# A change to a kernel

A Trainium2 kernel in Tile. Each change is traced through the code before it is run; then its result is given, and at the end why.

## The inputs

From the reference program:

~~~python
D_MODEL = 1024
BATCH = 1
SEQ = 256
DEPTH = 2
CHUNK = 64
Q_BLOCK = 128
N_A_LAYERS = DEPTH // 2
N_B_LAYERS = DEPTH - N_A_LAYERS
DIFF_HEADS = 8
DIFF_HEAD_DIM = D_MODEL // (2 * DIFF_HEADS)
DIFF_V_DIM = 2 * DIFF_HEAD_DIM
SB_HEADS = 16
SB_HEAD_DIM = D_MODEL // SB_HEADS
PEER_HEADS = 8
PEER_N_KEYS = 128
PEER_N_EXPERTS = PEER_N_KEYS * PEER_N_KEYS
PEER_TOPK = 16
PEER_QUERY_DIM = 128
PEER_HALF = PEER_QUERY_DIM // 2
PEER_TOKEN_BLOCK = 128
ROPE_THETA = 10000.0
LN_EPS = 1e-5
RMS_EPS = 1e-5
DEEPNORM_ALPHA = (2.0 * DEPTH) ** 0.25
DEEPNORM_BETA = (8.0 * DEPTH) ** -0.25
DEPTH_2 = 1
N_HEADS = 8
HEAD_DIM = D_MODEL // N_HEADS
ATTN_WIDTH = N_HEADS * HEAD_DIM
ROT_DIM = HEAD_DIM // 4
ROPE_THETA_2 = 500000.0
MOBA_BLOCK = 256
MOBA_TOPK = 3
Q_CHUNK = 32
LRU_WIDTH = D_MODEL
LRU_BLOCKS = 4
LRU_BLOCK_WIDTH = LRU_WIDTH // LRU_BLOCKS
CONV_WIDTH = 4
LRU_C = 8.0
D_FF = 4 * D_MODEL
NORM_EPS = 1e-6
MASK_VALUE = -1e30
_drawn_inputs = setup_inputs
def setup_inputs(seed=0):
    out = dict(first_inputs(seed))
    for name, value in second_inputs(seed + 1).items():
        if name != "x":
            out[name + "_2"] = value
    return out
def setup_inputs(seed=0):
    import zlib
    import numpy as np
    out = dict(_drawn_inputs(seed))
    spreads = {}
    factors = {'subln_g_a': 3.643, 'conv_b_2': 2.686, 'b_rg_a_2': 49.081, 'b_rg_i_2': 23.731}
    for name, (base, spread) in spreads.items():
        noise = np.random.default_rng([zlib.crc32(name.encode()), seed]).standard_normal(out[name].shape)
        drawn = base * np.exp(spread * noise) if base else spread * noise
        out[name] = jnp.asarray(drawn.astype(out[name].dtype))
    for name, factor in factors.items():
        out[name] = (out[name] * factor).astype(out[name].dtype)
    return out
~~~

## The kernel

This version passes the check below. Parts that the changes do not touch are left out, as marked.

~~~python
import math
from contextlib import ExitStack
import numpy as np
import concourse.bass as bass
import concourse.tile as tile
from concourse import mybir
F32 = mybir.dt.float32
F32R = mybir.dt.float32r
F16 = mybir.dt.float16
U16 = mybir.dt.uint16
I32 = mybir.dt.int32
AF = mybir.ActivationFunctionType
ALU = mybir.AluOpType
AX = mybir.AxisListType
P = 128
D = 1024
T = 256
NB = 2
KD = D // P
ALPHA = (2.0 * 2) ** 0.25
NEG = -1e30
LOWEST = -3.4028234663852886e38
GSCALE = 2.0 ** 14
NJ = 4
PARTS = 3
DEFER = 6
ROUTE_US = 1.25
GROUP_US = 1.65
GSPLIT = 112
class Stream:
    def __init__(self, nc, raw, parts, srcs, ahead, split_ahead):
        self.nc, self.raw, self.parts, self.srcs = nc, raw, parts, srcs
        self.ahead, self.split_ahead = ahead, split_ahead
        self.loaded, self.cut, self.used = [], [], 0
        self.own, self.extra = {}, 0
    def load(self, upto):
        while len(self.loaded) < min(upto, len(self.srcs)):
            i = len(self.loaded)
            t = self.raw.tile([P, 1024], F32, tag="raw", name=f"raw{i}")
            self.nc.sync.dma_start(t, self.srcs[i])
            self.loaded.append(t)
    def split(self, upto, oldest):
        while len(self.cut) < min(upto, len(self.srcs)):
# ... lines 44 to 52 left out
            hi = pool.tile([P, 1024], F32R, tag="hi" + n, name=f"hi{i}")
            lo = pool.tile([P, 1024], F32R, tag="lo" + n, name=f"lo{i}")
            self.nc.scalar.copy(hi, raw)
            self.nc.vector.tensor_sub(lo, raw, hi)
            self.loaded[i] = None
            self.cut.append((hi, lo))
    def next(self):
        i = self.used
        self.used += 1
        self.load(i + 1 + self.ahead)
        self.split(i + 1 + self.split_ahead + self.extra, i)
        got = self.cut[i]
        self.cut[i] = None
        return got
    def keep(self, first, count, pool):
        for i in range(self.used + first, self.used + first + count):
            assert i >= len(self.cut)
            self.own[i] = pool
class Background:
    def __init__(self):
        self.live, self.owed, self.taken, self.budget = [], {}, 0, 0.0
    def add(self, gen):
        self.live.append(gen)
    def two_banks(self):
        while self.taken == 2:
            yield
        self.taken += 1
# ... lines 80 to 95 left out
    def drain(self):
        while self.live:
            self.tick()
class Kernel:
    def __init__(self, tc, ctx, a):
# ... lines 101 to 103 left out
        self.const = ctx.enter_context(tc.tile_pool(name="const", bufs=1))
        self.psp = ctx.enter_context(tc.tile_pool(name="psp", bufs=1, space=bass.MemoryType.PSUM))
        self.dram = ctx.enter_context(tc.tile_pool(name="dram", bufs=1, space=bass.MemoryType.DRAM))
        raw = ctx.enter_context(tc.tile_pool(name="raw", bufs=4))
        parts = ctx.enter_context(tc.tile_pool(name="parts", bufs=PARTS))
# ... lines 109 to 111 left out
        self.xh = c.tile([P, KD, T], F32R, tag="xh", name="xh")
        self.xl = c.tile([P, KD, T], F32R, tag="xl", name="xl")
        self.passed = []
        self.jd = c.tile([P, NB, D], F32, tag="jd", name="jd")
        self.eps = {}
        for eps in (1e-5, 1e-6):
            self.eps[eps] = c.tile([P, 1], F32, tag=f"eps{eps}", name=f"eps{eps}")
            self.nc.gpsimd.memset(self.eps[eps], eps)
        self.ident = c.tile([P, P], F32, tag="ident", name="ident")
        self.nc.sync.dma_start(self.ident, a["c_ident"])
    def ps(self, tag):
        self.n += 1
        return self.psp.tile([P, 512], F32, tag=tag, name=f"ps_{tag}{self.n}", bufs={"acc": 4, "h": 2, "m": 2}[tag])
    def mm3(self, out, lh, ll, rh, rl, start, stop):
        mm = self.nc.tensor.matmul
        mm(out, lh, rh, start=start, stop=False)
        mm(out, lh, rl, start=False, stop=False)
        mm(out, ll, rh, start=False, stop=stop)
    def part(self, hi, lo, src):
        self.nc.scalar.copy(hi, src)
        self.nc.vector.tensor_sub(lo, src, hi)
    def proj_t(self, xh, xl, banks="h"):
        hi, lo = self.st.next()
        hi = hi.rearrange("p (k n) -> p k n", k=KD)
        lo = lo.rearrange("p (k n) -> p k n", k=KD)
        o = self.ps(banks)[:, :T]
        for k in range(KD):
            rh, rl = (x[k // 2][:, k % 2] if isinstance(x, tuple) else x[:, k] for x in (xh, xl))
            self.mm3(o, hi[:, k], lo[:, k], rh, rl, k == 0, k == KD - 1)
        return o
    def mm_n(self, acc, xh, xl, hi, lo, start, stop):
        mm = self.nc.tensor.matmul
        for x, w, a, b in ((xh, hi, start, False), (xh, lo, False, False), (xl, hi, False, stop)):
            for half in range(2):
                mm(acc[half], x, w[:, half * 512 : half * 512 + 512], start=a, stop=b)
    def proj_n(self, xh, xl, count, pool, defer, ready=None):
        self.st.keep(count - defer, defer, pool)
        acc, held = None, []
# ... lines 150 to 153 left out
                acc = [[self.ps("acc") for _ in range(2)] for _ in range(NB)]
# ... lines 155 to 168 left out
    def proj_half(self, xh, xl, dst, banks="h"):
        acc = [self.ps(banks) for _ in range(NB)]
        mm = self.nc.tensor.matmul
        for j in range(4):
            hi, lo = self.st.next()
# ... lines 174 to 181 left out
        for b in range(NB):
            self.nc.scalar.copy(dst[:, b], acc[b])
        self.bg.tick()
    def junction(self, first):
        ctx = ExitStack()
        jp = ctx.enter_context(self.tc.tile_pool(name=f"j{self.n}", bufs=1, side="right", reuse_waits="tile"))
        self.n += 1
        self.st.keep(first, NJ, jp)
        return ctx
    def half_pass(self, b, tiles):
        acc = self.ps("h")
# ... lines 193 to 202 left out
        if b:
            for i, ps in enumerate(self.passed):
                self.nc.scalar.copy(self.jd[:, i, :512], ps)
            self.passed = []
    def rsqrt(self, pool, out, v, eps, scale=1.0):
        nc = self.nc
        x, y, z = (pool.tile([P, 1], F32, tag=f"rs_{c}", name=f"rs{c}{self.n}", bufs=2) for c in "xyz")
        self.n += 1
        nc.scalar.activation(y, v, AF.Ln, scale=scale, bias=self.eps[eps])
        nc.scalar.activation(y, y, AF.Exp, scale=-0.5)
        nc.vector.tensor_scalar(x, v, scale, eps, ALU.mult, ALU.add)
        yield
        nc.vector.scalar_tensor_tensor(z, y, y, x, ALU.mult, ALU.mult)
        nc.vector.tensor_scalar(z, z, -0.5, 1.5, ALU.mult, ALU.add)
        nc.vector.tensor_tensor(out, y, z, ALU.mult)
        yield
    def bcast(self, pool, src, tag):
        t = pool.tile([P, D], F32, tag=tag, name=f"{tag}{self.n}")
        self.n += 1
        self.nc.sync.dma_start(t, src.unsqueeze(0).to_broadcast([P, D]))
        return t
    def gains(self, pool, tag, *srcs, late=None):
        t = pool.tile([P, len(srcs), D], F32, tag=tag, name=f"gains{self.n}")
        self.n += 1
        for i, src in enumerate(srcs):
            load = lambda i=i, src=src: self.nc.sync.dma_start(t[:, i], src.unsqueeze(0).to_broadcast([P, D]))
            if late is None:
                load()
            else:
                late.append(load)
        return [t[:, i] for i in range(len(srcs))]
    def transposed(self, b, h, src, dst=None):
        ps = self.ps("m")
        for j in range(4):
            k = h * 4 + j
            self.nc.tensor.transpose(ps[:, j * P : j * P + P], src[:, k * P : k * P + P], self.ident)
        v = ps.rearrange("p (k t) -> p k t", k=4)
        sl = (slice(None), slice(h * 4, h * 4 + 4), slice(b * P, b * P + P))
        xh, xl = dst or (self.xh, self.xl)
        self.part(xh[sl], xl[sl], v)
    def norm(self, pool, b, acc, x, g, beta):
        nc = self.nc
        y = pool.tile([P, D], F32, tag="ln_y", name=f"lny{self.n}", bufs=2)
        st = pool.tile([P, 2, 6], F32, tag="ln_s", name=f"lns{self.n}", bufs=2)
        mv = pool.tile([P, 2], F32, tag="ln_m", name=f"lnm{self.n}", bufs=2)
        r = pool.tile([P, 1], F32, tag="ln_r", name=f"lnr{self.n}", bufs=2)
# ... lines 249 to 264 left out
    def layer_norm(self, pool, acc, x, g, beta, after=None):
        tiles = []
# ... lines 267 to 297 left out
            out += [a["w_rg2"][half], a["w_rg2"][2 + half]]
        out += [w[8 + j] for j in range(8)] + [a["w_ba2"][j] for j in range(8)] + [a["w_bl2"][j] for j in range(8)]
        out += [a["w_out2"][j] for j in range(8)] + [a["w_up2"][j] for j in range(32)] + [a["w_down2"][j] for j in range(32)]
        return out
    def plan_peer(self, layer):
        a = self.a
        return [x[layer, i] for x, n in ((a["peer_w_q"], 8), (a["peer_u"], P), (a["peer_v"], P)) for i in range(n)]
    def layer0(self, pool_x):
        nc, tc, a = self.nc, self.tc, self.a
        with ExitStack() as ctx:
            one = ctx.enter_context(tc.tile_pool(name="l0", bufs=1))
            tctx = ctx.enter_context(ExitStack())
            two = tctx.enter_context(tc.tile_pool(name="l0b", bufs=2))
            nc.scalar.preload_act_table_set("natural_log_exp_and_others")
            xt = one.tile([P, KD, T], F32, tag="xt", name="xt0")
            for i in range(4):
                nc.scalar.dma_start(xt[:, 2 * i : 2 * i + 2], a["xT"][:, 2 * i : 2 * i + 2])
                if i < 2:
                    self.st.load(i + 1)
            for i in range(4):
                sl = (slice(None), slice(2 * i, 2 * i + 2))
                self.part(self.xh[sl], self.xl[sl], xt[sl])
                if i < 2:
                    self.st.split(i + 1, 0)
            cos = one.tile([P, T], F32, tag="cos", name="cos0")
            sin = one.tile([P, T], F32, tag="sin", name="sin0")
            nc.sync.dma_start(cos, a["c_cos"])
            nc.sync.dma_start(sin, a["c_sin"])
            ones = one.tile([P, P], F32, tag="ones", name="ones0")
            nc.gpsimd.memset(ones, 1.0 / P)
            lp = one.tile([P, 4, 64], F32, tag="lp", name="lp0")
            nc.sync.dma_start(lp.rearrange("p a b -> p (a b)"), a["lam"].unsqueeze(0).to_broadcast([P, 256]))
            gcol = one.tile([P, 1], F32, tag="gcol", name="gcol0")
            nc.sync.dma_start(gcol, a["subln"])
            nc.vector.tensor_scalar(gcol, gcol, 0.8, None, ALU.mult)
            lprod = one.tile([P, 2, 64], F32, tag="lprod", name="lprod0")
            ls = one.tile([P, 2], F32, tag="ls", name="ls0")
            lam = one.tile([P, 1], F32, tag="lamc", name="lam0")
            nc.vector.tensor_tensor(lprod, lp[:, 0:4:2], lp[:, 1:4:2], ALU.mult)
            nc.vector.tensor_reduce(ls, lprod, AX.X, ALU.add)
            nc.scalar.activation(ls, ls, AF.Exp)
            nc.vector.tensor_tensor(lam, ls[:, 0:1], ls[:, 1:2], ALU.subtract)
            nc.vector.tensor_scalar(lam, lam, 0.8 - 0.6 * math.exp(0.0), None, ALU.add)
            x = pool_x.tile([P, NB, D], F32, tag="x", name="x0")
            oh = one.tile([P, KD, T], F32R, tag="oh", name="oh0")
            ol = one.tile([P, KD, T], F32R, tag="ol", name="ol0")
            v = self.jd
            halves, past, done = set(), set(), set()
            def rope(o, n):
                z = two.tile([P, T], F32, tag="z", name=f"z{n}")
                sw = two.tile([P, T], F32, tag="sw", name=f"sw{n}", bufs=4)
                mc = two.tile([P, T], F32, tag="mc", name=f"mc{n}", bufs=4)
                r = two.tile([P, T], F32, tag="rr", name=f"rr{n}", bufs=4)
                nc.scalar.copy(z, o)
                nc.vector.tensor_tensor(mc, o, cos, ALU.mult)
                for q in range(4):
                    to, src = slice(32 * q, 32 * q + 32), slice(32 * (q ^ 1), 32 * (q ^ 1) + 32)
                    nc.gpsimd.tensor_tensor(sw[to], z[src], sin[src], ALU.mult)
                yield
                nc.vector.tensor_tensor(r, mc, sw, ALU.add)
                yield r
            def scores(q, k):
                s = [self.ps("acc") for _ in range(2)]
                for qb in range(NB):
                    for m in range(2):
                        rows = slice(64 * m, 64 * m + 64)
                        nc.tensor.matmul(
                            s[m][:, P * qb : P * qb + P * (qb + 1)],
                            q[rows, qb * P : qb * P + P],
                            k[rows, : P * (qb + 1)],
                            start=True,
                            stop=True,
                            tile_position=(64 * m, 0),
                        )
                return s
            def head(h, s):
                blocks = (slice(0, P), slice(P, 3 * P))
                p = two.tile([P, 2, 3 * P], F32, tag="p", name=f"p{h}", bufs=3)
                aa = two.tile([P, 3, P], F32, tag="aa", name=f"aa{h}", bufs=3)
                mx = two.tile([P, 2, 2], F32, tag="mx", name=f"mx{h}", bufs=4)
                sm = two.tile([P, 2, 2], F32, tag="sm", name=f"sm{h}", bufs=4)
                for m in range(2):
                    late = s[m][:64, 64:448].rearrange("p (a b) -> p a b", b=64)[:, 0:5:4]
                    nc.vector.memset(late, NEG)
                    for qb in range(NB):
                        nc.vector.tensor_reduce(mx[:, qb, m : m + 1], s[m][:, blocks[qb]], AX.X, ALU.max)
                nc.vector.tensor_scalar(mx, mx, -0.125, None, ALU.mult)
                yield
                for m in range(2):
                    for qb in range(NB):
                        nc.scalar.activation(
                            p[:, m, blocks[qb]],
                            s[m][:, blocks[qb]],
                            AF.Exp,
                            bias=mx[:, qb, m : m + 1],
                            scale=0.125,
                            accum_out=sm[:, qb, m : m + 1],
                        )
                past.add(h)
                yield
                nc.vector.reciprocal(sm, sm)
                nc.vector.tensor_scalar(sm[:, :, 1], sm[:, :, 1], lam, None, ALU.mult)
                af = aa.rearrange("p a b -> p (a b)")
                for qb in range(NB):
                    c = blocks[qb]
                    nc.vector.tensor_scalar(p[:, 1, c], p[:, 1, c], sm[:, qb, 1:2], None, ALU.mult)
                    nc.vector.scalar_tensor_tensor(af[:, c], p[:, 0, c], sm[:, qb, 0:1], p[:, 1, c], ALU.mult, ALU.subtract)
                yield
                yield from self.bg.two_banks()
                at = self.ps("m")
                for i in range(3):
                    nc.tensor.transpose(at[:, i * P : i * P + P], aa[:, i], self.ident)
                yield
                ast = two.tile([P, 3 * P], F32, tag="ast", name=f"ast{h}", bufs=6)
                nc.scalar.copy(ast, at[:, : 3 * P])
                yield
                while h // 4 not in halves:
                    yield
                yield from self.bg.two_banks()
                o = self.ps("m")[:, :T]
                dv = slice(h * P, h * P + P)
                nc.tensor.matmul(o, v[:, 0, dv], ast[:, :T], start=True, stop=False)
                nc.tensor.matmul(o[:, P:T], v[:, 1, dv], ast[:, T:], start=False, stop=True)
                sq = two.tile([P, T], F32, tag="sq", name=f"sq{h}", bufs=4)
                of = two.tile([P, T], F32, tag="of", name=f"of{h}", bufs=4)
                nc.scalar.activation(sq, o, AF.Square)
                nc.scalar.copy(of, o)
                yield
                yield from self.bg.two_banks()
                ms = self.ps("m")[:, :T]
                nc.tensor.matmul(ms, ones, sq, start=True, stop=True)
                yield
                rs = two.tile([P, T], F32, tag="rs", name=f"rs{h}")
                nc.scalar.activation(rs, ms, AF.Ln, bias=self.eps[1e-5])
                nc.scalar.activation(rs, rs, AF.Exp, scale=-0.5)
                nc.vector.scalar_tensor_tensor(of, of, gcol, rs, ALU.mult, ALU.mult)
                yield
                self.part(oh[:, h], ol[:, h], of)
                done.add(h)
            def chunk(h, parts):
                q, k = (next(r) for r in parts)
                yield
                yield
                self.bg.add(head(h, scores(q, k)))
            def qk_head(h):
                parts = []
                for i in "qk":
                    parts.append(rope(self.proj_t(self.xh, self.xl), f"{i}0{h}"))
                    next(parts[-1])
                    self.bg.tick()
                self.bg.add(chunk(h, parts))
            self.proj_half(self.xh, self.xl, v[:, :, :512])
            halves.add(0)
            nc.sync.dma_start(x, a["x"].rearrange("(b p) d -> p b d", p=P))
            for h in range(KD):
                qk_head(h)
            self.proj_half(self.xh, self.xl, v[:, :, 512:])
            halves.add(1)
            gb, bb = self.gains(one, "xt", a["ln_g"][0, 0], a["ln_b"][0, 0])
            j = self.junction(KD)
            acc = self.proj_n(oh, ol, KD, one, 3, lambda k: k in done and len(past) == 8)
            tctx.close()
            two = tctx.enter_context(tc.tile_pool(name="l0n", bufs=1, reuse_waits="tile"))
            self.layer_norm(two, acc, x, gb, bb)
            j.close()
            return x
    def layer1(self, spill):
        nc, tc, a = self.nc, self.tc, self.a
        mm = nc.tensor.matmul
        with ExitStack() as ctx:
            one = ctx.enter_context(tc.tile_pool(name="l1", bufs=1))
            tctx = ctx.enter_context(ExitStack())
            two = tctx.enter_context(tc.tile_pool(name="l1b", bufs=2))
            nc.scalar.preload_act_table_set("natural_log_exp_and_others")
            W = 3 * P
            mask = one.tile([P, W], F32, tag="mask", name="mask1")
            nc.sync.dma_start(mask, a["c_mask1"])
            tri = one.tile([P, 2, P], F32, tag="tri", name="tri1")
            nc.sync.dma_start(tri, a["c_tri"])
            oh = one.tile([P, KD, T], F32R, tag="oh", name="oh1")
            ol = one.tile([P, KD, T], F32R, tag="ol", name="ol1")
            x = one.tile([P, NB, D], F32, tag="x", name="x1")
            halves, past, done = set(), set(), set()
            def head(c, hh, z):
                n = f"1{c}{hh}"
                f32 = lambda t: two.tile([P, W], F32, tag=t, name=t + n)
                zm = two.tile([P, W], F32, tag="zm", name="zm" + n, bufs=4)
                nc.vector.tensor_tensor(zm, z[:, :W], mask, ALU.add)
                yield
                e = f32("e")
                nc.scalar.activation(e, zm, AF.Abs)
                nc.scalar.activation(e, e, AF.Exp, scale=-1.0)
                nc.scalar.activation(e, e, AF.Ln, bias=1.0)
                yield
                sp = f32("sp")
                nc.vector.scalar_tensor_tensor(sp, zm, 0.0, e, ALU.max, ALU.add)
                yield
                r = self.ps("acc")
                mm(r[:, :W], tri[:, 0], sp, start=True, stop=False)
                mm(r[:, P : 2 * P], tri[:, 1], sp[:, 2 * P :], start=False, stop=True)
                yield
                w = two.tile([P, W], F32, tag="w", name="w" + n, bufs=10)
                nc.vector.tensor_tensor(w, zm, r[:, :W], ALU.subtract)
                yield
                nc.scalar.activation(w, w, AF.Exp)
                past.add((c, hh))
                yield
                while c // 4 not in halves:
                    yield
                yield from self.bg.two_banks()
                o = self.ps("m")[:, :T]
                v, dv = self.jd, slice(c * P, c * P + P)
                mm(o, v[:, 0, dv], w[:, :T], start=True, stop=False)
                mm(o[:, P:T], v[:, 1, dv], w[:, T:], start=False, stop=True)
                yield
                rows = slice(64 * hh, 64 * hh + 64)
                self.part(oh[rows, c], ol[rows, c], o[rows])
                done.add((c, hh))
            def chunk(c, k, q):
                zs = [self.ps("acc") for _ in range(2)]
                for hh in range(2):
                    r = slice(64 * hh, 64 * hh + 64)
                    mm(zs[hh][:, :T], k[r, :P], q[r], start=True, stop=True, tile_position=(64 * hh, 0))
                for hh in range(2):
                    r = slice(64 * hh, 64 * hh + 64)
                    mm(zs[hh][:, T:W], k[r, P:], q[r, P:], start=True, stop=True, tile_position=(64 * hh, 0))
                for hh in range(2):
                    self.bg.add(head(c, hh, zs[hh]))
                yield
            halves.add(0)
            nc.sync.dma_start(x, spill)
            for c in range(KD):
                k, q = (two.tile([P, T], F32, tag=t, name=f"{t}1{c}") for t in "kq")
                nc.scalar.copy(k, self.proj_t(self.xh, self.xl))
                self.bg.tick()
                nc.scalar.activation(q, self.proj_t(self.xh, self.xl), AF.Copy, scale=0.125)
                self.bg.tick()
                self.bg.add(chunk(c, k, q))
            self.proj_half(self.xh, self.xl, self.jd[:, :, 512:])
            halves.add(1)
            gb = self.bcast(one, a["ln_g"][1, 0], "lng")
            bb = self.bcast(one, a["ln_b"][1, 0], "lnb")
            j = self.junction(KD)
            acc = self.proj_n(oh, ol, KD, one, 4, lambda c: {(c, 0), (c, 1)} <= done and len(past) == 16)
            tctx.close()
            two = tctx.enter_context(tc.tile_pool(name="l1n", bufs=1, reuse_waits="tile"))
            self.layer_norm(two, acc, x, gb, bb)
            j.close()
            nc.sync.dma_start(spill, x)
    def peer(self, layer, spill, begin):
        nc, tc, a = self.nc, self.tc, self.a
        mm = nc.tensor.matmul
        H = self.dram.tile([P, P, T], F32, tag="H", name=f"H{layer}", bufs=1)
        gctx, lctx, rctx = ExitStack(), ExitStack(), ExitStack()
        G = []
        hl, ring = [], self.jd.rearrange("p a d -> p (a d)")
        def fetch(upto):
            while len(hl) < min(upto, P // 2):
                n = len(hl)
                c = n % 3 * 512
                hl.append(ring[:, c : c + 512].rearrange("p (a t) -> p a t", a=2))
                nc.scalar.dma_start(hl[n], H[:, 2 * n : 2 * n + 2])
        with ExitStack() as ctx:
            one = ctx.enter_context(tc.tile_pool(name=f"u1{layer}", bufs=1))
            two = ctx.enter_context(tc.tile_pool(name=f"u2{layer}", bufs=2))
            rp = rctx.enter_context(tc.tile_pool(name=f"r{layer}", bufs=1, side="right"))
            iota = one.tile([P, P], F16, tag="iota", name=f"iota{layer}")
            iotak = rp.tile([P, 16, 8], F16, tag="iotak", name=f"iotak{layer}")
            sk = rp.tile([P, 8, P], F32, tag="sk", name=f"sk{layer}")
            nc.sync.dma_start(sk.rearrange("p h n -> p (h n)"), a["sub_keys"][layer])
            nc.sync.dma_start(iota, a["c_iota"])
            nc.sync.dma_start(iotak, a["c_iotak"])
            IX = [rp.tile([P, 2, 16, 8], U16, tag=f"ix{b}", name=f"ix{layer}{b}") for b in range(NB)]
            PO = [rp.tile([P, 16, 8], U16, tag=f"po{b}", name=f"po{layer}{b}") for b in range(NB)]
            GS = [rp.tile([P, 16, 8], F32, tag=f"gs{b}", name=f"gs{layer}{b}") for b in range(NB)]
            twice = lambda v: v.rearrange("p (t r) -> p t r", r=2)
            *IDT, GH, GL = (twice(ring[:, 1024 + 256 * i : 1280 + 256 * i].bitcast(F16)) for i in range(4))
            halves = {0}
            def top16(vals, idx, src, w):
                nc.vector.max(vals[:, :8], src)
                nc.vector.max_index(idx[0], vals[:, :8], src)
                nc.vector.match_replace(w, vals[:, :8], src, LOWEST)
                nc.vector.max(vals[:, 8:], w)
                nc.vector.max_index(idx[1], vals[:, 8:], w)
            scores = {}
            def score():
                for h in range(8):
                    while h // 4 not in halves or len(scores) > 1:
                        yield
                    ps = self.ps("m")
                    for b in range(NB):
                        nc.tensor.transpose(ps[:, b * P : b * P + P], self.jd[:, b, h * P : h * P + P], self.ident)
                    yield
                    qt = rp.tile([P, T], F32, tag="qt", name=f"qt{layer}{h}", bufs=2)
                    nc.scalar.copy(qt, ps[:, :T])
                    yield
                    sc = [self.ps("acc") for _ in range(2)]
                    for b in range(NB):
                        t = slice(b * P, b * P + P)
                        for c in range(2):
                            r = slice(64 * c, 64 * c + 64)
                            mm(sc[c][:, t], qt[r, t], sk[r, h], start=True, stop=True, tile_position=(64 * c, 0))
                    yield
                    scores[h] = sc
            def routing():
                for h in range(8):
                    while h not in scores:
                        yield
                    sc = scores[h]
                    for b in range(NB):
                        vt = rp.tile([P, 2, 16], F32, tag="vt", name=f"vt{layer}{h}{b}")
                        scr = rp.tile([P, 512], F32, tag="scr", name=f"scr{layer}{h}{b}")
                        w, cf = scr[:, :256], scr[:, 256:]
                        for c in range(2):
                            top16(vt[:, c], (IX[b][:, c, :8, h], IX[b][:, c, 8:, h]), sc[c][:, b * P : b * P + P], w[:, c * P : c * P + P])
                            yield 1.0
                        nc.vector.tensor_tensor(
                            cf.rearrange("p (a b) -> p a b", a=16),
                            vt[:, 0].unsqueeze(2).to_broadcast([P, 16, 16]),
                            vt[:, 1].unsqueeze(1).to_broadcast([P, 16, 16]),
                            ALU.add,
                        )
                        gs = rp.tile([P, 16], F32, tag="gs16", name=f"gs16{layer}{h}{b}")
                        nc.vector.max(gs[:, :8], cf)
                        nc.vector.max_index(PO[b][:, :8, h], gs[:, :8], cf)
                        nc.vector.match_replace(w, gs[:, :8], cf, LOWEST)
                        yield 1.34
                        nc.vector.max(gs[:, 8:], w)
                        nc.vector.max_index(PO[b][:, 8:, h], gs[:, 8:], w)
                        nc.vector.tensor_copy(GS[b][:, :, h], gs)
                        if b:
                            del scores[h]
                        yield 0.75
                for b in range(NB):
                    gm = rp.tile([P, 1, 8], F32, tag="gm", name=f"gm{layer}{b}")
                    nc.vector.tensor_copy(gm, GS[b][:, 0:1])
                    nc.vector.tensor_tensor(GS[b], GS[b], gm.to_broadcast([P, 16, 8]), ALU.subtract)
                yield
                for b in range(NB):
                    nc.scalar.activation(GS[b], GS[b], AF.Exp)
                yield
                for b in range(NB):
                    sm = rp.tile([P, 8], F32, tag="gsum", name=f"gsum{layer}{b}")
                    nc.vector.tensor_reduce(sm, GS[b].rearrange("p j h -> p h j"), AX.X, ALU.add)
                    nc.vector.reciprocal(sm, sm)
                    nc.vector.tensor_tensor(GS[b], GS[b], sm.unsqueeze(1).to_broadcast([P, 16, 8]), ALU.mult)
                    ids = []
                    for c in range(2):
                        pu = rp.tile([P, 16, 8], U16, tag="pu", name=f"pu{layer}{b}{c}")
                        pf = rp.tile([P, 16, 8], F16, tag="pf", name=f"pf{layer}{b}{c}")
                        xf = rp.tile([P, 16, 8], F16, tag="xf", name=f"xf{layer}{b}{c}")
                        if c == 0:
                            nc.vector.tensor_scalar(pu, PO[b], 4, None, ALU.logical_shift_right)
                        else:
                            nc.vector.tensor_scalar(pu, PO[b], 15, None, ALU.bitwise_and)
                        nc.vector.tensor_copy(pf, pu)
                        nc.vector.tensor_copy(xf, IX[b][:, c])
                        idf = rp.tile([P, 16, 8], F32, tag=f"idf{c}", name=f"idf{layer}{b}{c}")
                        yield 0.5
                        for k in (0, 8):
                            e = rp.tile([P, 8, 16, 8], F16, tag="scr", name=f"e{layer}{b}{c}{k}")
                            full = [P, 8, 16, 8]
                            nc.vector.tensor_tensor(
                                e,
                                iotak[:, k : k + 8].unsqueeze(2).to_broadcast(full),
                                pf.unsqueeze(1).to_broadcast(full),
                                ALU.is_equal,
                            )
                            nc.vector.tensor_tensor(e, e, xf[:, k : k + 8].unsqueeze(2).to_broadcast(full), ALU.mult)
                            yield 1.2
                            for n in (4, 2, 1):
                                nc.vector.tensor_tensor(e[:, :n], e[:, :n], e[:, n : 2 * n], ALU.add)
                            if k == 0:
                                nc.vector.tensor_copy(idf, e[:, 0])
                            else:
                                nc.vector.tensor_tensor(idf, idf, e[:, 0], ALU.add)
                            yield 0.8
# ... lines 675 to 684 left out
                    gsc = rp.tile([P, P], F32, tag="gsc", name=f"gsc{layer}{b}")
# ... lines 686 to 691 left out
                for c, first, end in ((gctx, GSPLIT, P), (lctx, 0, GSPLIT)):
                    gp = c.enter_context(tc.tile_pool(name=f"g{layer}{first}", bufs=1, side="right"))
                    G.append((gp.tile([P, end - first, T], F32, tag="G", name=f"G{layer}{first}"), first, end))
                oh = {}
                for q in range(T // 4 + 2):
                    if q < T // 4:
                        t = slice(4 * q, 4 * q + 4)
                        full = [P, 4, P // 2, 2]
                        oh1 = one.tile(full, F16, tag="oh1", name=f"oh1{layer}{q}")
                        oh[q] = two.tile([P, 3, 4, P], F16, tag="oh3", name=f"oh3{layer}{q}", bufs=3)
# ... lines 702 to 708 left out
                    if q >= 2:
                        g, o = q - 2, oh.pop(q - 2)
                        ps = self.ps("acc")
                        for j in range(4):
                            out = ps[:, j * P : j * P + P]
                            mm(out, o[:, 0, j], o[:, 1, j], start=True, stop=False)
                            mm(out, o[:, 0, j], o[:, 2, j], start=False, stop=True)
                        for gt, first, end in G:
                            nc.scalar.activation(
# ... lines 718 to 726 left out
            hp = ctx.enter_context(tc.tile_pool(name=f"u3{layer}", bufs=2))
            def store(i):
                if i in hs:
                    nc.sync.dma_start(H[:, 2 * i : 2 * i + 2], hs.pop(i))
# ... lines 731 to 733 left out
            for i in range(P):
                o = self.proj_t(self.xh, self.xl)
                if i % 2 == 0:
                    hs[i // 2] = hp.tile([P, 2, T], F32, tag="hs", name=f"hs{layer}{i}")
# ... lines 738 to 746 left out
        with ExitStack() as ctx:
            vx = ctx.enter_context(tc.tile_pool(name=f"vx{layer}", bufs=1, reuse_waits="tile"))
            vctx = ctx.enter_context(ExitStack())
            two = vctx.enter_context(tc.tile_pool(name=f"v2{layer}", bufs=3, reuse_waits="tile"))
# ... lines 751 to 753 left out
            def weigh():
                i = len(wl)
                fetch(i // 2 + 3)
                w = ring[:, 1536 + i % 2 * T : 1536 + (i % 2 + 1) * T]
                pool, n = (two, "") if i < last else (lp, str(i))
                wh, wo = (pool.tile([P, T], F32R, tag=t + n, name=f"{t}{layer}{i}") for t in ("wh", "wo"))
                g, first, _ = G[0 if i >= GSPLIT else 1]
                nc.vector.tensor_tensor(w, g[:, i - first], hl[i // 2][:, i % 2], ALU.mult)
                wl.append((wh, wo))
                return wh, wo, w
            for i in range(2):
                self.part(*weigh())
            nc.scalar.preload_act_table_set("natural_log_exp_and_others")
            acc = [[self.ps("acc") for _ in range(2)] for _ in range(NB)]
            held = []
            for i in range(P):
                if i == GSPLIT:
                    lctx.close()
                    j = self.junction(P - i)
                    lp = lctx.enter_context(tc.tile_pool(name=f"ln{layer}", bufs=1, side="right", reuse_waits="tile"))
# ... lines 774 to 777 left out
                if i == P // 2:
                    xr = vx.tile([P, NB, D], F32, tag="xr", name=f"xr{layer}")
# ... lines 780 to 784 left out
                if more:
                    self.part(*more)
                wh, wo = wl[i]
                for b in range(NB):
# ... lines 789 to 797 left out
            tp = ctx.enter_context(tc.tile_pool(name=f"n{layer}", bufs=1, reuse_waits="tile"))
# ... lines 799 to 803 left out
    def mean_square(self, pool, out, halves, eps):
        nc = self.nc
        junk = pool.tile([P, 512], F32, tag="ms_j", name=f"msj{self.n}", bufs=2)
        ss = pool.tile([P, 2], F32, tag="ms_s", name=f"mss{self.n}", bufs=2)
        for h in range(2):
            nc.scalar.activation(junk, halves[h], AF.Square, accum_out=ss[:, h : h + 1])
        yield
        nc.vector.tensor_tensor(ss[:, 0:1], ss[:, 0:1], ss[:, 1:2], ALU.add)
        yield from self.rsqrt(pool, out, ss[:, 0:1], eps, 1.0 / D)
    def pre_norm(self, pool, x, gain):
        nc = self.nc
        r = pool.tile([P, 1], F32, tag="pn_r", name=f"pnr{self.n}", bufs=2)
        u = pool.tile([P, D], F32, tag="ln_y", name=f"pnu{self.n}", bufs=2)
# ... lines 817 to 826 left out
    def post_norm(self, pool, acc, x, gain, out=None):
        nc = self.nc
        r = pool.tile([P, 1], F32, tag="qn_r", name=f"qnr{self.n}", bufs=2)
        u = pool.tile([P, D], F32, tag="qn_u", name=f"qnu{self.n}", bufs=2)
# ... lines 831 to 841 left out
    def softplus_neg(self, pool, out, lam):
        nc = self.nc
        e, y, y2, acc = (pool.tile([P, KD], F32, tag=f"sp_{c}", name=f"sp_{c}") for c in ("e", "y", "y2", "a"))
# ... lines 845 to 859 left out
    def block2(self, spill):
        nc, tc, a = self.nc, self.tc, self.a
        mm = nc.tensor.matmul
        outer = ExitStack()
        keep = outer.enter_context(tc.tile_pool(name="b2o", bufs=1))
        with ExitStack() as ctx:
            one = ctx.enter_context(tc.tile_pool(name="b2", bufs=1))
            two = ctx.enter_context(tc.tile_pool(name="b2b", bufs=2))
            W = 3 * P
            kn = one.tile([P, NB, D], F32, tag="kn", name="kn2")
            rr, aa = ([one.tile([P, 2, T], F32, tag=f"{t}{i}", name=f"{t}{i}2") for i in range(4)] for t in ("rr", "aa"))
            gl, ii, xc, gg, ga = (one.tile([P, KD, T], F32, tag=t, name=t + "2") for t in ("gl", "ii", "xc", "gg", "ga"))
            cos = one.tile([P, NB, 16], F32, tag="cos", name="cos2")
            sin = one.tile([P, NB, 16], F32, tag="sin", name="sin2")
            nc.sync.dma_start(cos, a["c_cos2"])
            nc.sync.dma_start(sin, a["c_sin2"])
            cv = one.tile([P, KD, 8], F32, tag="cv", name="cv2")
            nc.sync.dma_start(cv, a["cols2"])
            mask = one.tile([P, W], F32, tag="mask", name="mask2")
            nc.sync.dma_start(mask, a["c_mask2"])
            qk = [self.jd, kn]
            v = keep.tile([P, NB, D], F32, tag="vh", name="v2")
            ah = one.tile([P, KD, T], F32R, tag="ah", name="ah2")
            al = one.tile([P, KD, T], F32R, tag="al", name="al2")
            blocks = (slice(0, P), slice(P, W))
            finished, gated, gelus, lru_out = set(), set(), set(), []
            def rope(t, half):
                for b in range(NB):
                    z = t[:, b, half * 512 : half * 512 + 512].rearrange("p (h d) -> p h d", h=4)
                    x1, x2 = z[:, :, :16], z[:, :, 16:32]
                    c, s = (y[:, b : b + 1].to_broadcast([P, 4, 16]) for y in (cos, sin))
                    m = [one.tile([P, 4, 16], F32, tag=f"rm{j}", name=f"rm{j}{self.n}{b}") for j in range(4)]
                    for o, (i, j) in zip(m, ((x1, c), (x2, s), (x2, c), (x1, s))):
                        nc.vector.tensor_tensor(o, i, j, ALU.mult)
                    nc.vector.tensor_tensor(x1, m[0], m[1], ALU.subtract)
                    nc.vector.tensor_tensor(x2, m[2], m[3], ALU.add)
                self.n += 1
            def head(h):
                n = f"2{h}"
                d = slice(h * P, h * P + P)
                pt = self.ps("acc")
                for i in range(2):
                    for b in range(NB):
                        c = (2 * i + b) * P
                        nc.tensor.transpose(pt[:, c : c + P], qk[i][:, b, d], self.ident)
                yield
                th = two.tile([P, 2, T], F32, tag="th", name="th" + n)
                nc.scalar.copy(th.rearrange("p a b -> p (a b)"), pt)
                yield
                s = self.ps("acc")
                for qb in range(NB):
                    q, k = slice(qb * P, qb * P + P), slice(0, (qb + 1) * P)
                    mm(s[:, blocks[qb]], th[:, 0, q], th[:, 1, k], start=True, stop=True)
                yield
                sm = two.tile([P, W], F32, tag="sm", name="sm" + n)
                p = two.tile([P, W], F32, tag="p", name="p" + n)
                mx = two.tile([P, 2], F32, tag="mx", name="mx" + n)
                su = two.tile([P, 2], F32, tag="su", name="su" + n)
                nc.vector.tensor_tensor(sm, s[:, :W], mask, ALU.add)
                scale = P ** -0.5
                for qb in range(NB):
                    nc.vector.tensor_reduce(mx[:, qb : qb + 1], sm[:, blocks[qb]], AX.X, ALU.max)
                nc.vector.tensor_scalar(mx, mx, -scale, None, ALU.mult)
                yield
                for qb in range(NB):
                    nc.scalar.activation(
                        p[:, blocks[qb]], sm[:, blocks[qb]], AF.Exp, bias=mx[:, qb : qb + 1], scale=scale, accum_out=su[:, qb : qb + 1]
                    )
                yield
                nc.vector.reciprocal(su, su)
                for qb in range(NB):
                    nc.vector.tensor_scalar(p[:, blocks[qb]], p[:, blocks[qb]], su[:, qb : qb + 1], None, ALU.mult)
                yield
                yield
                yield from self.bg.two_banks()
                at = self.ps("m")
                for i in range(3):
                    c = slice(i * P, i * P + P)
                    nc.tensor.transpose(at[:, c], p[:, c], self.ident)
                yield
                pt = two.tile([P, W], F32, tag="pt", name="pt" + n)
                nc.scalar.copy(pt, at[:, :W])
                yield
                yield from self.bg.two_banks()
                o = self.ps("m")[:, :T]
                mm(o, v[:, 0, d], pt[:, :T], start=True, stop=False)
                mm(o[:, P:T], v[:, 1, d], pt[:, T:], start=False, stop=True)
                yield
                self.part(ah[:, h], al[:, h], o)
                finished.add(h)
            def lru():
                decay = one.tile([P, KD], F32, tag="decay", name="decay2")
                lam = one.tile([P, KD], F32, tag="lam", name="lam2")
# ... lines 953 to 958 left out
                for i in range(4 + 3):
# ... lines 960 to 972 left out
                    if 0 <= i - 2 < 4:
                        sq[i - 2] = two.tile([P, 2, T], F32, tag="m2", name=f"m2{i - 2}")
# ... lines 975 to 985 left out
                for i in range(4 + 2):
# ... lines 987 to 993 left out
                    if i >= 2:
                        lh, ll = (one.tile([P, 2, T], F32R, tag=f"{t}{i - 2}", name=f"l{t}{i}") for t in ("rr", "aa"))
                        self.part(lh, ll, xc[:, pairs[i - 2]])
                        lru_out.append((lh, ll))
                    if 0 <= i - 1 < 4:
# ... lines 999 to 1001 left out
            def heads():
                for h in range(8):
                    self.bg.add(head(h))
                    yield
                    yield
            def project(dst, c):
                nc.scalar.copy(dst[:, c], self.proj_t(self.xh, self.xl))
            for dst in (qk[0], qk[1], v):
                for half in range(2):
# ... lines 1011 to 1016 left out
            for half in range(2):
                ch = one.tile([P, 4, T], F32R, tag="ch", name=f"ch{half}")
                cl = one.tile([P, 4, T], F32R, tag="cl", name=f"cl{half}")
                for j in range(4):
                    c = half * 4 + j
                    o = self.proj_t(self.xh, self.xl)
                    xp = two.tile([P, T + 3], F32, tag="xp", name=f"xp{c}")
                    nc.gpsimd.memset(xp[:, :3], 0.0)
                    nc.scalar.copy(xp[:, 3:], o)
                    y = xc[:, c]
                    nc.scalar.activation(y, o, AF.Identity, scale=cv[:, c, 3:4], bias=cv[:, c, 4:5])
# ... lines 1028 to 1030 left out
                    for dst in (ga, gl):
                        project(dst, c)
                        if dst is ga:
                            self.part(ch[:, j], cl[:, j], y)
                        self.bg.tick()
                nc.scalar.preload_act_table(AF.Sigmoid)
# ... lines 1037 to 1066 left out
            xp = outer.enter_context(tc.tile_pool(name="b2x", bufs=1, side="right"))
            x = xp.tile([P, NB, D], F32, tag="x", name="x2")
            nc.sync.dma_start(x, spill)
            gains = self.gains(xp, "gains", a["attn_post_norm_2"][0], a["mlp_pre_norm_2"][0])
            mh = keep.tile([P, KD, T], F32R, tag="vh", name="mh2")
            ml = keep.tile([P, KD, T], F32R, tag="vl", name="ml2")
            for c in range(KD + 1):
                if c < KD:
                    o = self.proj_t(*zip(*lru_out), "acc")
                if c:
                    self.part(mh[:, c - 1], ml[:, c - 1], gl[:, c - 1])
                if c < KD:
                    nc.vector.tensor_tensor(gl[:, c], o, gl[:, c], ALU.mult)
                    nc.vector.tensor_tensor(gl[:, c], gl[:, c], ya[:, c], ALU.add)
        with ExitStack() as ctx:
            two = ctx.enter_context(tc.tile_pool(name="b2n", bufs=1, reuse_waits="tile"))
            late = ctx.enter_context(tc.tile_pool(name="b2d", bufs=1, reuse_waits="tile"))
# ... lines 1084 to 1098 left out
        with ExitStack() as ctx:
            one = ctx.enter_context(tc.tile_pool(name="mlp", bufs=1))
            two = ctx.enter_context(tc.tile_pool(name="mlpb", bufs=2))
            F = 32
            uh = one.tile([P, F, T], F32R, tag="uh", name="uh2")
            ul = one.tile([P, F, T], F32R, tag="ul", name="ul2")
            x = one.tile([P, NB, D], F32, tag="x", name="x3")
            nc.sync.dma_start(x, spill)
            gain = self.bcast(one, a["mlp_post_norm_2"][0], "gain")
            r0 = one.tile([P, NB, 512], F32, tag="r0", name="r0")
            squares = []
            for c in range(4, F + 1):
# ... lines 1111 to 1119 left out
                if squares:
                    self.part(uh[:, c - 1], ul[:, c - 1], squares.pop())
                if c < F:
                    r = two.tile([P, T], F32, tag="r", name=f"r{c}")
# ... lines 1124 to 1129 left out
def body(tc, a, stop="all"):
    nc = tc.nc
    with ExitStack() as ctx:
        ctx.enter_context(tc.manual_schedule())
        k = Kernel(tc, ctx, a)
        with tc.tile_pool(name="xa", bufs=1) as px:
# ... lines 1136 to 1139 left out
            spill = k.dram.tile([P, NB, D], F32, tag="xs", name="xs")
# ... lines 1141 to 1149 left out
        def begin(pool, late):
            (pre,) = k.gains(pool, "pre", a["attn_pre_norm_2"][0], late=late)
            return lambda temps, x: lambda b: k.pre_norm(temps, x[:, b], pre)
# ... lines 1153 to 1157 left out
def layout(i):
# ... lines 1159 to 1163 left out
    def cols(w):
        return np.ascontiguousarray(w.reshape(KD, P, -1, P).transpose(2, 1, 0, 3)).reshape(-1, P, KD * P)
    def rows(w):
        return np.ascontiguousarray(w.reshape(-1, P, D))
    def halves(w):
        return np.ascontiguousarray(w.reshape(4, 2, P, 2, 512).transpose(3, 0, 2, 1, 4)).reshape(8, P, D)
# ... lines 1170 to 1179 left out
    r["c_cos"] = np.ascontiguousarray(np.tile(np.cos(ang).T, (4, 1))).astype(f)
    r["c_sin"] = np.ascontiguousarray(np.concatenate([np.sin(ang).T, -np.sin(ang).T] * 2)).astype(f)
    r["c_ident"] = np.eye(P, dtype=f)
    r["c_iota"] = np.tile(np.arange(P).reshape(1, P), (P, 1)).astype(np.float16)
    r["c_iotak"] = np.tile(np.repeat(np.arange(16), 8).reshape(1, 16, 8), (P, 1, 1)).astype(np.float16)
# ... lines 1185 to 1191 left out
    r["c_mask1"] = np.concatenate([strict, np.zeros((P, P), f), strict], 1)
    r["c_tri"] = np.stack([(k >= q).astype(f), np.ones((P, P), f)], 1)
    w = i["w_in_2"][0]
    r["w_qkv2"] = np.concatenate([halves(w[:, j * D : (j + 1) * D]) for j in range(3)])
# ... lines 1196 to 1218 left out
def kernel(**inputs):
    import concourse.bacc as bacc
    from concourse.bass_utils import run_bass_kernel_spmd
    nc = bacc.Bacc("TRN2", target_bir_lowering=False, num_devices=1)
    arrays = {k: np.ascontiguousarray(v) for k, v in layout({k: np.asarray(v) for k, v in inputs.items()}).items()}
    a = {k: nc.dram_tensor(k, v.shape, mybir.dt.from_np(v.dtype), kind="ExternalInput").ap() for k, v in arrays.items()}
    a["out"] = nc.dram_tensor("out", (T, D), F32, kind="ExternalOutput").ap()
    with tile.TileContext(nc) as tc:
        body(tc, a)
    r = run_bass_kernel_spmd(nc, [arrays], core_ids=[0])
    return r.results[0]["out"].reshape(1, T, D)
~~~

## The check

Each version is built for the chip and then run in the instruction-level simulator with its race detector on. The run must end, and the outputs must be finite and agree with the reference within bounds. A version can fail by a data race, a semaphore race, a deadlock, NaN or inf, wrong values, a read of memory that it has not written, or a refusal by the build. The simulator fills memory that was never written with NaN and refuses most reads of bytes that still belong to an earlier tile. Tile gives a tile its slot at its first write; tiles of one tag take their slots in the order in which the code first writes them, while other ready work may be reordered; a deadlock over slots is found when the kernel is built.

## Change 1, to the kernel above

~~~diff
--- before.py
+++ after.py
@@ -472,8 +472,10 @@
             W = 3 * P
             mask = one.tile([P, W], F32, tag="mask", name="mask1")
             nc.sync.dma_start(mask, a["c_mask1"])
-            tri = one.tile([P, 2, P], F32, tag="tri", name="tri1")
-            nc.sync.dma_start(tri, a["c_tri"])
+            tri = one.tile([P, 2, P], F32R, tag="tri", name="tri1")
+            tri_in = one.tile([P, 2, P], F32, tag="tri_in", name="tri_in1")
+            nc.sync.dma_start(tri_in, a["c_tri"])
+            nc.scalar.copy(tri, tri_in)
             oh = one.tile([P, KD, T], F32R, tag="oh", name="oh1")
             ol = one.tile([P, KD, T], F32R, tag="ol", name="ol1")
             x = one.tile([P, NB, D], F32, tag="x", name="x1")
@@ -481,7 +483,7 @@
             def head(c, hh, z):
                 n = f"1{c}{hh}"
                 f32 = lambda t: two.tile([P, W], F32, tag=t, name=t + n)
-                zm = two.tile([P, W], F32, tag="zm", name="zm" + n, bufs=4)
+                zm = two.tile([P, W], F32, tag="zm", name="zm" + n, bufs=6)
                 nc.vector.tensor_tensor(zm, z[:, :W], mask, ALU.add)
                 yield
                 e = f32("e")
@@ -492,9 +494,14 @@
                 sp = f32("sp")
                 nc.vector.scalar_tensor_tensor(sp, zm, 0.0, e, ALU.max, ALU.add)
                 yield
+                sh, sl = (two.tile([P, W], F32R, tag=t, name=t + n) for t in ("sh", "sl"))
+                self.part(sh, sl, sp)
+                yield
                 r = self.ps("acc")
-                mm(r[:, :W], tri[:, 0], sp, start=True, stop=False)
-                mm(r[:, P : 2 * P], tri[:, 1], sp[:, 2 * P :], start=False, stop=True)
+                mm(r[:, :W], tri[:, 0], sh, start=True, stop=False)
+                mm(r[:, :W], tri[:, 0], sl, start=False, stop=False)
+                mm(r[:, P : 2 * P], tri[:, 1], sh[:, 2 * P :], start=False, stop=False)
+                mm(r[:, P : 2 * P], tri[:, 1], sl[:, 2 * P :], start=False, stop=True)
                 yield
                 w = two.tile([P, W], F32, tag="w", name="w" + n, bufs=10)
                 nc.vector.tensor_tensor(w, zm, r[:, :W], ALU.subtract)
~~~

### Trace

1. The diff, hunk by hunk.
   - Hunk 1: `tri` becomes F32R. A new `tri_in` F32 [P, 2, P] in pool `one` (1024 bytes) takes the DMA, and `nc.scalar.copy(tri, tri_in)` fills `tri`.
   - Hunk 2: tag `zm` goes from 4 to 6 slots of 1536 bytes.
   - Hunk 3: new tags `sh`, `sl`, F32R [P, 384], 2 slots each in `two`. There is a `self.part(sh, sl, sp)`, one more `yield`, and four matmuls into the "acc" bank `r` instead of two.

2. Who writes `tri` before its first read? `nc.sync.dma_start(tri_in, a["c_tri"])` writes all [P, 2, P], then the ACT copy writes all of `tri`. Shapes agree. The matmuls read `tri[:, 0]` and `tri[:, 1]`, both written. Tile orders DMA to copy and copy to matmul through the tiles. The DRAM array stays F32 and lands in an F32 tile, so the HWDGE transfer casts nothing. The cast sits in an ACT copy to F32R, the form `part` already uses.

3. Can the ACT copy stall a cycle? It waits on a sync-queue DMA traced just before it. What the sync queue holds ahead of that DMA was also traced earlier, and needs only earlier work. Every edge points backwards in program order, so no cycle arises.

4. Operand types. All four matmuls pair F32R `tri` with F32R `sh` or `sl`, and `mm3` does the same with F32R parts. Output spans are `r[:, :384]` and `r[:, 128:256]`, at most 1536 bytes in one bank. `sh[:, 2 * P :]` has 128 columns, matching the 128-column output. Reads are from SBUF, writes to PSUM, and contraction is over 128 partitions. Nothing here breaks an operand rule.

5. Accumulation flags. The first matmul has `start=True` over columns 0..383, so all bits it needs are cleared and then set. The second adds `sl` over the same columns. The third and fourth have `start=False` on columns 128..255, whose bits are set, so they add. The Trainium skill's PSUM page says a matmul without `first_mm` adds where the bit is set. The sum is tri0·(sh+sl) everywhere, plus ones·(sh+sl)[256:] in columns 128..255, as before.

6. Precision. `part` gives sh = rounded sp and sl = rounded (sp − sh). The matrices in `c_tri` are `(k >= q)` and ones, exact in F32R. No low-by-low product is dropped, since the stationary side has no low part. What stays is the rounding of `sl`, far below the sums. For a large negative masked `zm`, e = exp(−|zm|) = 0, ln(1) = 0 and sp = max(zm, 0) + 0 = 0, so both parts are 0 and finite.

7. Does the extra yield break the `zm` slots? Take a tick as advancing each live generator once, older first; `tick` is left out, so this is the working reading. Per c there are two ticks and two heads. Old stages: zm 0, e 1, sp 2, r 3, w 4. New stages: zm 0, e 1, sp 2, part 3, r 4, w 5. If heads of c write zm at tick t, heads of c+1 do at t+2, c+2 at t+4 and c+3 at t+6. The last read for c is at t+5, after c+2's write and before c+3's. Live zm tiles are then 3 × 2 = 6, equal to `bufs=6`. With 4 slots the c+2 write would have been traced ahead of c's release, so the new count covers exactly that.

8. Slots of `sp`, `e`, `sh`, `sl`. `e` is written at stage 1 and read at 2. `sp` is written at 2 and last read by `part` at 3. `sh`/`sl` are written at 3 and read by matmuls at 4. Each lives one tick, with two heads per chunk and the next pair two ticks later. Two slots suffice.

9. The "acc" ring of four banks. Chunk c takes two `zs` at tick u, freed by zm at u+1. r(c) is now taken at u+5 and freed at u+6. zs(c+2) is taken at u+4 and freed at u+5. At u+5 the banks held are zs(c+2) ×2 and r(c) ×2, four in all. At u+6 chunk c+3 takes two. By rotation it reuses zs(c+2)'s banks, free since u+5. r(c+1) at u+7 reuses r(c)'s, free since u+6. First trip c=0: only zs(1), then r(0) behind zs(2). Last trip c=7: no later zs compete. No bank is requested before its holder's last read is traced.

10. `w` with 10 slots: all heads shift by the same tick. Tile w[14], head (7,0), needs w[4], head (2,0), which leaves once `halves` holds 0, true from the start. Heads of c = 4..7 hold 8, and c = 3 up to 2 more: 10 at most. The "m" part after `two_banks` only moves later.

11. Does the longer latency break `proj_n`? Its `ready` needs `len(past) == 16`, and the last chunk now reaches `past` on its eighth tick rather than its seventh. How `proj_n` waits is in left-out lines, as is the number of ticks inside `proj_half`. `defer` of 4 is unchanged. Whether one more tick exhausts the kept weight tiles cannot be read, so it stays a residual risk. Once ready, all `r` banks are released, since `past.add` follows the w subtraction, so the four "acc" banks are free.

12. Space in `layer1` at the junction, bytes per partition.
    - const: xh, xl, jd 24576 + ident 512 + eps 64 = 25152. Raw is 16384, parts 24576. Subtotal 66112.
    - `one`: mask 1536, tri 1024, tri_in 1024, oh and ol 16384, x 8192, lng and lnb 8192, four kept pairs 32768 = 69120.
    - `two`: k and q 4096, zm 9216, e and sp 6144, sh and sl 6144, w 15360 = 40960.
    - junction: 4 × 8192 = 32768.
    - Total 208960 against about 208 KiB, leaving about 3,900.
    
    Is the `xa` pool (8192) still open? With it, the peer phase would hold 66112 + 131072 (G) + 8192 + xr 8192 + wh/wo 6144 = 219712, over the limit in code that builds. So it is closed by then. For comparison, `layer0` sums as 66112 + 53344 + 47872 + 8192 + 32768 = 208288, only 672 less. Unseen constants would have to exceed 4032 bytes to matter.

13. Engine neighbours. `part` puts `scalar.copy(sh, sp)` on ACT after the DVE write of sp, and `tensor_sub(lo, src, hi)` on DVE after that copy. Tile supplies both waits. Both DVE inputs start at partition 0, so no quadrant mismatch. ACT function Copy stays in every table set, so Exp and Ln remain valid.

14. Weighing. The riskiest new access is the c+2 `zm` write ahead of c's last read, closed by `bufs=6`. Next come the space margin of about 3,900 bytes and the unseen waiting in `proj_n`. Values stay equivalent and every new byte is written first. The forecast is a pass, with a deadlock over slots or a space refusal the likeliest ways to be wrong.

Verdict before the run: it passes the check (chance of passing: 80 in 100).

### Result

The version passed the check. It also gave the right result on a Trainium2 chip.

## Why change 1 passed

A near version deadlocked:

~~~text
DeadlockException: Deadlock detected!
Tile zm120_11151 (needed by I-11152, InstTensorTensor from kernel.py::487) is waiting for a slot of tag 'zm' of pool 'l1b' (bufs=4); all of that tag's slots are held by zm100_10957, zm101_10959, zm110_11045, zm111_11047.
Tile raw314_11333 (needed by I-11334, InstDMACopy from kernel.py::40) is waiting for a slot of tag 'raw' of pool 'raw' (bufs=4); all of that tag's slots are held by raw310_11105, raw311_11157, raw312_11215, raw313_11269.
[cut]
~~~

From that version to this one:

~~~diff
--- before.py
+++ after.py
@@ -484,5 +484,5 @@
                 n = f"1{c}{hh}"
                 f32 = lambda t: two.tile([P, W], F32, tag=t, name=t + n)
-                zm = two.tile([P, W], F32, tag="zm", name="zm" + n, bufs=4)
+                zm = two.tile([P, W], F32, tag="zm", name="zm" + n, bufs=6)
                 nc.vector.tensor_tensor(zm, z[:, :W], mask, ALU.add)
                 yield
~~~

The added stage `self.part(sh, sl, sp)` with its own `yield` puts the last read of `zm`, `nc.vector.tensor_tensor(w, zm, r[:, :W], ALU.subtract)`, one tick later. Two heads start per chunk, and `self.bg.tick()` runs twice per chunk. If a tick advances each generator once (its body is left out), chunk 0 writes `zm` at t and now reads it last at t+5. Chunk 1 writes at t+2 and chunk 2 at t+4, so six `zm` tiles are live. `bufs=6` holds them, and chunk 3 at t+6 finds chunk 0's slots free.

The near version differs only in `bufs=4`. Its message names `zm120` waiting for slots held by `zm100`, `zm101`, `zm110` and `zm111`: chunk 2's first head against both heads of chunks 0 and 1. The holders' releasing subtractions likely stand behind that blocked write in the vector engine's order, since `body` enters `tc.manual_schedule()`. The `raw314` wait is likely a consequence of the stopped stream.

The rule comes from the code and the message: under `tc.manual_schedule()`, when a tag's writes and the oldest tile's last read are on one engine, as here, the tag needs as many slots as tiles that must be live at once before that read is issued. Before the change the last read fell at t+4, traced ahead of chunk 2's write if older generators run first, so four slots sufficed.

The trace in hindsight. The forecast was right. Step 7 decided it: three chunks of two heads give six live `zm` tiles, and it predicted that with four slots chunk 2's write would come ahead of chunk 0's release, which is what the near version's message shows. The sum in step 12 recounts to 208960.

Steps 7 and 9 rest on a reading of `tick`, which is left out; the message supports that reading for `zm`. Step 11 left open how `proj_n` and `proj_half` wait. The pass settles that the extra tick does not stall them here, and that the unseen constants fit within the space. The chip run also gave the right result.

To carry over. When a stage with its own `yield` is added to an interleaved generator under `tc.manual_schedule()`, recount the slots of each tag whose tiles live across it: where the tag's writes and the oldest tile's last read are on one engine, tiles that must be live at once before that read is issued must not outnumber `bufs`.
